# A change to a kernel

A Trainium2 kernel in raw Bass. Each change is traced through the code before it is run; then its result is given, and at the end why.

## The inputs

From the reference program:

~~~python
D_MODEL = 1024
BATCH = 1
SEQ = 256
DEPTH = 2
GRID_W = 64
CTX_LEN = 256
HEAD_DIM = 64
MIX_WIDTH = D_MODEL
A_HEADS = 6
A_KV = 2
A_WINDOW = 128
A_BLOCK = 128
B_HEADS = 4
B_KV = 2
B_BLOCK = 128
C_HEADS = 6
NA_KH = 8
NA_KW = 16
D_FF = 2816
ROPE_THETA = 10000.0
EPS = 1e-6
N_MOD = 9
NEG = -1e30
KV_WIDTHS = (A_KV, A_KV, B_KV, B_KV, C_HEADS, C_HEADS)
W_IN_COLS = MIX_WIDTH + sum(KV_WIDTHS) * HEAD_DIM
DEPTH_2 = 1
RWKV_HEADS = 8
RWKV_HEAD_DIM = 64
RWKV_DIM = RWKV_HEADS * RWKV_HEAD_DIM
RWKV_W_LORA = 64
RWKV_A_LORA = 64
RWKV_G_LORA = 128
RWKV_GN_EPS = 64e-5
MLA_HEADS = 8
MLA_Q_LORA = 256
MLA_KV_LORA = 128
MLA_NOPE_DIM = 64
MLA_ROPE_DIM = 32
MLA_V_DIM = 64
MLA_DIM = MLA_HEADS * MLA_V_DIM
ROPE_BASE = 10000.0
DIFF_HEADS = 4
DIFF_QK_DIM = 64
DIFF_V_DIM = 2 * DIFF_QK_DIM
DIFF_DIM = DIFF_HEADS * DIFF_V_DIM
REL_BUCKETS = 32
REL_MAX_DISTANCE = 128
CONV_WIDTH = 3
N_BRANCHES = 3
Q_BLOCK = 128
NORM_EPS = 1e-6
MLA_COLS = MLA_Q_LORA + MLA_KV_LORA + MLA_ROPE_DIM
def setup_inputs(seed=0):
    out = dict(first_inputs(seed))
    for name, value in second_inputs(seed + 1).items():
        if name != "x":
            out[name + "_2"] = value
    return out
def setup_inputs(seed=0):
    import zlib
    import numpy as np
    out = dict(_drawn_inputs(seed))
    spreads = {}
    factors = {'norm_ffn1': 8.0,
     'norm_mix': 8.0,
     'q_norm_glob': 8.0,
     'k_norm_glob': 8.0,
     'sink_win': 8.0,
     'rpb_nbr': 8.0,
     'norm_ffn2': 8.0,
     'b_gate_2': 2.699,
     'rwkv_w2_2': 38.654,
     'rwkv_a0_2': 5.447,
     'rwkv_k_k_2': 22.506,
     'rwkv_k_a_2': 3.374,
     'rwkv_ln_w_2': 16.006,
     'rwkv_ln_b_2': 36.051,
     'mla_q_norm_2': 8.0,
     'mla_kv_norm_2': 7.249,
     'diff_subln_2': 12.447,
     'ffn_conv_b_2': 13.861,
     'norm_ffn_2': 5.307}
    for name, (base, spread) in spreads.items():
        noise = np.random.default_rng([zlib.crc32(name.encode()), seed]).standard_normal(out[name].shape)
        drawn = base * np.exp(spread * noise) if base else spread * noise
        out[name] = jnp.asarray(drawn.astype(out[name].dtype))
    for name, factor in factors.items():
        out[name] = (out[name] * factor).astype(out[name].dtype)
    return out
~~~

## The kernel

This version passes the check below. Parts that the changes do not touch are left out, as marked.

~~~python
import numpy as np
import concourse.bass as bass
from concourse import mybir
from concourse.alu_op_type import AluOpType as ALU
F32 = mybir.dt.float32
F32R = mybir.dt.float32r
I32 = mybir.dt.int32
ACT = mybir.ActivationFunctionType
AX = mybir.AxisListType
P = 128
D = 1024
KC = D // P
S = 256
T = 2 * S
FF = 2816
FC = FF // P
L1 = 2
HD = 64
NMOD = 9
EPS = 1e-6
NEG = -1e30
SLAB = KC * 2 * P
NBR_ROWS = 4
NBR_COLS = 64
NBR_DR = 2 * NBR_ROWS - 1
# ... lines 26 to 54 left out
def q_columns():
    base = {"win": 0, "glob": 6 * HD, "nbr": 10 * HD}
    cols = []
# ... lines 58 to 72 left out
class Columns:
    def __init__(self):
        self.at, self.n = {}, 0
# ... lines 76 to 78 left out
def vector_columns():
    v = Columns()
    for l in range(L1):
        v.add(("b_ada", l), NMOD * KC)
    for l in range(L1):
# ... lines 84 to 86 left out
        v.add(("k_gain", l), 1)
        v.add(("sink", l), 6)
    v.add("norm_final", KC)
# ... lines 90 to 95 stand in the diff
        v.add(n, 4)
    v.add("mla_q_norm", 2)
    v.add("mla_kv_norm", 1)
    v.add("subln", 1)
    v.add("norm_ffn_2", KC)
    for j in range(3):
        v.add(("conv_w", j), 2 * FC)
    v.add("conv_b", 2 * FC)
# ... lines 104 to 107 left out
VC = vector_columns()
# ... lines 109 to 122 left out
    c.kept = c.n
# ... lines 124 to 134 left out
def constants():
    t = np.zeros((P, CC.n), np.float32)
    def put(name, a):
        a = np.asarray(a, np.float32)
        t[:, CC.at[name]:CC.at[name] + a.shape[1]] = a
    p = np.arange(P)
    put("ident", np.eye(P))
    put("ones", np.ones((P, P)))
    put("half_ones", (p[:, None] // 64 == p[None, :] // 64))
    put("swap", (p[:, None] == (p[None, :] ^ 32)))
    put("fold", np.stack([(p == 32 * q + s) for q in range(4) for s in range(2)], 1))
    tok = np.arange(S)
    inv = (np.float32(10000.0) ** (-np.arange(16, dtype=np.float32) / np.float32(16))).astype(np.float32)
    ang = np.concatenate([(tok // 64).astype(np.float32)[:, None] * inv,
                          (tok % 64).astype(np.float32)[:, None] * inv], 1)
    put("cos", np.cos(ang).T[p % 32])
    put("sin", np.sin(ang).T[p % 32] * np.where(p % 64 < 32, -1.0, 1.0)[:, None])
    q = np.arange(2 * P).reshape(2, P)
    m = np.where(np.abs(q[:, :, None] - tok[None, None, :]) <= 128, 0.0, NEG)
    put("win_mask", m.transpose(1, 0, 2).reshape(P, 2 * S))
    c = p % 64
    start = np.clip(c - 8, 0, NBR_COLS - 16)[:, None]
    kc = np.arange(NBR_COLS)[None, :]
    put("nbr_mask", np.where((kc >= start) & (kc < start + 16), 0.0, NEG))
    put("causal", np.where(p[:, None] >= p[None, :], 0.0, NEG))
    s, tt = (p % CH)[:, None], np.arange(CH)[None, :]
    lev = [(tt // (2 << n) == s // (2 << n)) & (tt // (1 << n) > s // (1 << n)) for n in range(6)]
    put("level", np.concatenate(lev, 1))
    put("strict", s < tt)
    put("incl", s <= tt)
    put("ident64", s == tt)
    put("eps", np.full((P, 1), EPS))
    put("eps_squared", np.full((P, 1), EPS * EPS))
    put("eps64", np.full((P, 1), HD * EPS))
    put("gn_eps", np.full((P, 1), 64e-5))
    put("sub_eps", np.full((P, 1), 1e-5))
    inv2 = (np.float32(10000.0) ** (-np.arange(0, MR, 2, dtype=np.float32) / np.float32(MR))).astype(np.float32)
    put("inv_freq", inv2[p % 16][:, None])
    put("rope_sign", np.where(p % 32 < 16, -1.0, 1.0)[:, None])
    return t
def bucket_starts():
    n = np.arange(0, 256)
    nf = np.maximum(n, 1).astype(np.float32)
    large = 16 + (np.log(nf / np.float32(16)) / np.float32(np.log(8.0)) * 16).astype(np.int32)
# ... lines 179 to 196 stand in the diff
    at = L1 * ADA_PANELS * P * ADA_TILES * P
    g, j = 0, ADA_FIRST
    for p in out:
# ... lines 200 to 206 stand in the diff
PHASE = {p.name: p for p in PHASES}
def panel_array(name, inp):
    def tiles(w, cols=None):
        w = np.asarray(w)
        if cols is not None:
            w = w[:, cols]
        k, n = w.shape
        return w.reshape(k // P, P, n // P, P).transpose(2, 1, 0, 3)
    def pairs(t):
        n, p, k, c = t.shape
        return t.reshape(n // 2, 2, p, k, c).transpose(0, 2, 1, 3, 4).reshape(n // 2, p, 2 * k, c)
    def wide(w, cols, width):
        w = np.asarray(w)[:, cols]
        n = w.shape[1] // width
        t = w.reshape(KC, P, n, width).transpose(2, 1, 0, 3)
# ... lines 222 to 229 stand in the diff
    if kind in ("down1", "down2"):
        t = tiles(inp[f"w_ffn{kind[4]}_down"][l])
        return t.reshape(KC, P, 2, 11, P).transpose(0, 2, 1, 3, 4).reshape(16, P, 11, P)
    if kind == "in":
        of = dict(zip("qkv", (q_columns(),) + kv_columns()))
        return pairs(tiles(inp["w_in"][l], sum([of[x][P * c:P * c + P] for x, c in IN_TILES], [])))
    if kind == "out":
        t = tiles(np.asarray(inp["w_out"][l])[q_columns(), :])[:, :, ATT, :]
# ... lines 238 to 264 left out
def lay_out(inp):
    stream = np.empty(STREAM_SIZE, np.float32)
    for l in range(L1):
        a = panel_array(("ada", l), inp)
        stream[l * a.size:(l + 1) * a.size].reshape(a.shape)[...] = a
    for p in PHASES:
        a = panel_array(p.name, inp)
# ... lines 272 to 277 stand in the diff
    def put_rows(name, v):
        v = np.asarray(v).reshape(1, -1)
        vec[:, VC.at[name]:VC.at[name] + v.shape[1]] = v
    for l in range(L1):
        put(("b_ada", l), inp["b_ada"][l])
        for n in ("norm_ffn1", "norm_mix", "norm_ffn2"):
            put((n, l), inp[n][l])
        put(("q_gain", l), inp["q_norm_glob"][l], 2)
# ... lines 286 to 300 left out
    def fm(x):
        x = np.asarray(x)
        return x.T.reshape(-1, P, x.shape[0]).transpose(1, 0, 2)
    uq = np.asarray(inp["mla_w_uq_2"][0]).reshape(2, P, MH, MN + MR).transpose(1, 0, 2, 3)
    half = MR // 2
    uq = np.concatenate([uq, uq[..., MN + half:], uq[..., MN:MN + half]], 3)
    ukv = np.asarray(inp["mla_w_ukv_2"][0]).reshape(P, MH, 2, MN).transpose(0, 2, 1, 3)
    small = np.concatenate([
        uq.reshape(P, -1), ukv.reshape(P, -1),
        np.concatenate([np.asarray(inp["rwkv_w2_2"][0]), np.asarray(inp["rwkv_a2_2"][0])], 0),
# ... lines 311 to 317 stand in the diff
        "pos_row": np.ascontiguousarray(np.broadcast_to(pos, (P, S))),
        "pos_col": np.ascontiguousarray(pos.reshape(2, P).T),
    }
# ... lines 321 to 324 left out
class Engine:
    def __init__(self, nc, queue, name):
        self.q, self.sem, self.n, self.seen = queue, nc.alloc_semaphore(name), 0, {}
    def after(self, *marks):
        for m in marks:
            if m is None:
                continue
            if isinstance(m, list):
                self.after(*m)
                continue
            sem, value = m
            if self.seen.get(sem.name, 0) < value:
                self.q.wait_ge(sem, value)
                self.seen[sem.name] = value
    def do(self, instruction):
        self.n += 1
        instruction.then_inc(self.sem, 1)
        return (self.sem, self.n)
    def last(self):
        return (self.sem, self.n) if self.n else None
class Count:
    def __init__(self, base, step=0, reg=None):
        self.base, self.step, self.reg = base, step, reg
    def plus(self, n):
        v = self.base + n
        return v if self.reg is None else self.reg * self.step + v
    def of(self, table):
        v = table[self.base]
        return v if self.reg is None else self.reg * (table[self.base + self.step] - v) + v
    def static(self):
        return self.reg is None
    def times(self, n):
        return Count(self.base * n, self.step * n, self.reg)
class Stream:
    def __init__(self, nc, e, source, buffers):
        self.nc, self.e, self.source = nc, e, source
        self.raw, self.hi, self.lo = buffers
        self.s_raw = [nc.alloc_semaphore(f"panel_loaded_{i}") for i in range(2)]
        self.s_hi = nc.alloc_semaphore("weights_hi_done")
        self.s_lo = nc.alloc_semaphore("weights_lo_done")
        self.s_ada = nc.alloc_semaphore("ada_panel_multiplied")
        self.s_pe = nc.alloc_semaphore("panel_multiplied")
# ... lines 367 to 373 stand in the diff
            self.there.setdefault(kind, []).append(count[slot])
            self.before.setdefault(kind, []).append(held[slot])
            held[slot] = (self.s_ada if kind == "ada" else self.s_lo, n + 1)
        self.s_first = [nc.alloc_semaphore(f"first_ada_panel_loaded_{j}") for j in range(ADA_FIRST)]
        for kind in (self.slot, self.there, self.before):
# ... lines 379 to 387 stand in the diff
        before = self.before[kind][n.base]
        if before is not None:
            values = [b[1] if b else None for b in self.before[kind]]
            sp.wait_ge(before[0], n.of(values))
        at = k.times(size).plus(offset)
        sp.dma_start(self.raw[slot][:, 0:tiles * P], self.source[bass.ds(at, size)].rearrange("(p n) -> p n", p=P))\
            .then_inc(self.s_raw[slot], 16)
    def load_first(self, j, dst):
        size = P * ADA_TILES * P
# ... lines 397 to 421 stand in the diff
        a, v = self.e.A.q, self.e.V.q
        s = Count(ph.first + j.base, j.step, j.reg)
        raw, to, n = self.raw[self.slot["own"][s.base]], s.base % 2, ph.tiles * P
        a.wait_ge(self.s_raw[self.slot["own"][s.base]], s.of(self.there["own"]))
        if not s.static() or s.base >= 2:
            a.wait_ge(self.s_pe, s.plus(-1))
        a.activation(self.hi[to][:, 0:n], raw[:, 0:n], ACT.Copy).then_inc(self.s_hi, 1)
# ... lines 429 to 431 left out
    def split_piece(self, ph, k, piece):
        a, v = self.e.A, self.e.V
        g = ph.first + k
        slot, to, half = self.slot["own"][g], g % 2, ph.tiles * P // 2
        cols = slice(half * (piece // 2), half * (piece // 2) + half)
        if piece == 0:
            a.q.wait_ge(self.s_raw[slot], self.there["own"][g])
            if g >= 2:
                a.q.wait_ge(self.s_pe, g - 1)
            self.first_half = a.do(a.q.activation(self.hi[to][:, cols], self.raw[slot][:, cols], ACT.Copy))
        elif piece == 2:
            a.q.activation(self.hi[to][:, cols], self.raw[slot][:, cols], ACT.Copy).then_inc(self.s_hi, 1)
# ... lines 444 to 455 left out
    def split_hi(self, ph, k, i):
        a, g, cols = self.e.A, ph.first + k, self.quarter(ph, i)
        slot, to = self.slot["own"][g], g % 2
        if i == 0:
            a.q.wait_ge(self.s_raw[slot], self.there["own"][g])
            a.q.wait_ge(self.s_pe, g - 1)
# ... lines 462 to 467 left out
    def split_lo(self, ph, k, i):
        v, g, cols = self.e.V, ph.first + k, self.quarter(ph, i)
        slot, to = self.slot["own"][g], g % 2
# ... lines 471 to 478 left out
    def run(self, name, multiply, evacuate, finish=None, ppg=1, loop=True, second=None, third=None, early=False, ahead=False):
        ph = PHASE[name]
        k = PHASES.index(ph)
        after = PHASES[k + 1] if k + 1 < len(PHASES) else None
# ... lines 483 to 486 left out
        def group(m):
# ... lines 488 to 494 left out
            lag = not m.static() or m.base >= 1
# ... lines 496 to 501 left out
            for part in range(ppg):
                nxt = Count(m.base * ppg + part + 1, m.step * ppg, m.reg)
                if nxt.static() and nxt.base == 1 and early:
                    pass
                elif not nxt.static() or nxt.base < ph.n:
                    self.split(ph, nxt)
# ... lines 508 to 526 stand in the diff
                                                  mybir.EngineType.DVE]) as i:
                for u in range(body):
                    group(Count(2 + u, body, i))
            for m in range(2 + body * rounds, n_groups):
# ... lines 531 to 535 left out
        done = Count(ph.first + ph.n)
        if second:
            second(Count(m - 1), (g0 + m - 1) % 2)
            third(Count(m - 1), (g0 + m - 1) % 2)
        if ahead:
# ... lines 541 to 548 stand in the diff
        if finish:
            finish(Count(m), (g0 + m) % 2, Count(g0 + m))
        self.groups += n_groups
def build(nc, ins, out):
    class e:
        pass
    e.T = Engine(nc, nc.tensor, "pe_done")
    e.A = Engine(nc, nc.scalar, "act_done")
    e.V = Engine(nc, nc.vector, "dve_done")
    e.G = Engine(nc, nc.gpsimd, "pool_done")
# ... lines 559 to 565 stand in the diff
    wlo = [sb(f"wlo{i}", [P, SLAB], F32R) for i in range(2)]
    H_AT = (nc.sbuf_base + 31) // 32 * 32
    h = sb("h", [P, KC, T])
    u_hi = sb("u_hi", [P, KC, T], F32R)
    u_lo = sb("u_lo", [P, KC, T], F32R)
    gates = nc.alloc_sbuf_tensor_at("gates", [P, 3 * KC, T], F32, offset=H_AT)[:, :, S:T]
    sil = [sb(f"sil{i}", [P, T]) for i in range(2)]
    prod = [sb(f"prod{i}", [P, T]) for i in range(2)]
    ssq = sb("ssq", [P, T])
    mod = sb("mod", [P, 2, L1 * NMOD * KC])
    mod_a = sb("mod_a", [P, L1, 3, 2, KC])
    mod_g = sb("mod_g", [P, L1, 3, 2, KC])
    arena_size = FC * T * 4 * 2
    ARENA_AT = (nc.sbuf_base + 31) // 32 * 32
    sb("arena", [P, arena_size // 4])
    bank_pairs = [nc.alloc_psum_tensor(f"bank{i}", [P, 1024], F32) for i in range(4)]
    banks = [bank_pairs[i // 2][:, 512 * (i % 2):512 * (i % 2) + 512] for i in range(8)]
    tables = [None, CC.kept]
    def cst(name, width=P, k=0):
        o = CC.at[name] + k
        if o >= CC.kept:
            return tables[0][:, o - tables[1]:o - tables[1] + width]
# ... lines 588 to 593 stand in the diff
            self.at = 0
        def new(self, name, shape, dt=F32):
            size = int(np.prod(shape[1:])) * 4
            t = nc.alloc_sbuf_tensor_at(name, shape, dt, offset=ARENA_AT + self.at)
            self.at += (size + 31) // 32 * 32
            assert self.at <= arena_size, (name, self.at, arena_size)
            return t
    s_vec, s_const, s_tok = [nc.alloc_semaphore(n) for n in ("vectors_loaded", "constants_loaded", "tokens_loaded")]
    st = Stream(nc, e, ins["stream"], (raw, whi, wlo))
    ar = Arena()
    first_ada = [ar.new(f"first_ada{j}", [P, SLAB]) for j in range(ADA_FIRST)]
    sp = nc.sync
    sp.dma_start(vec[:, :], ins["vec"]).then_inc(s_vec, 16)
    for j in range(2):
        st.load_first(j, first_ada[j][:, :])
    sp.dma_start(h[:, :, :], ins["tokens"]).then_inc(s_tok, 16)
    sp.dma_start(const[:, :], ins["const"][:, 0:CC.kept]).then_inc(s_const, 16)
    for j in range(2, 6):
        st.load_first(j, first_ada[j][:, :])
    st.load("own", Count(0), Count(0), PHASES[0].offset, PHASES[0].tiles)
# ... lines 614 to 619 stand in the diff
    pool = e.G
# ... lines 621 to 627 stand in the diff
            o = (l * 6 + hh) * NBR_DR
            pool.q.dma_start(stage[o:o + NBR_DR, pad:pad + RPB_W],
                             ins["rpb"][l, hh, 7 - (NBR_ROWS - 1):7 + NBR_ROWS, :]).then_inc(s_rpb, 16)
            n_rpb += 16
    pool.q.wait_ge(s_rpb, n_rpb)
    copies = skew[0:NBR_COLS * rows * SKEW].rearrange("(c r n) -> r c n", c=NBR_COLS, r=rows)
    source = stage[:, :].rearrange("r (o n) -> r o n", o=1)
    for i in range(8):
        pool.after((st.s_ada, ADA_FIRST + 2 + i))
        pool.q.dma_start(copies[:, 8 * i:8 * i + 8, :], source.to_broadcast([rows, 8, SKEW])).then_inc(s_rpb, 16)
# ... lines 638 to 645 left out
    s_row = nc.alloc_semaphore("mod_rows_copied")
    s_fold = nc.alloc_semaphore("mod_rows_folded")
    s_mod = nc.alloc_semaphore("mod_biased")
# ... lines 649 to 651 left out
    ada_done = [0]
    def ada_fold(x):
        pe.q.wait_ge(s_row, x.plus(1))
        if not x.static() or x.base >= 1:
            pe.q.wait_ge(s_mod, x.plus(0))
        for c in range(2):
            r = pe.q.matmul(banks[7][:, 8 * c:8 * c + 8], row[:, c * P:(c + 1) * P], cst("fold", 8), start=True, stop=True)
        r.then_inc(s_fold, 1)
        dve.q.wait_ge(s_fold, x.plus(1))
        at_ = x.times(KC).plus(0)
        bias = vec[:, bass.ds(at_ + VC.at[("b_ada", 0)], KC)].rearrange("p (o q c) -> p o q c", o=1, c=2)
# ... lines 663 to 675 stand in the diff
            for q in range(4):
                r = pe.q.matmul(banks[6][32 * q:32 * q + 32, 0:256], csil[:, 2 * k + i, :],
                                weights[:, i * D + q * 256:i * D + q * 256 + 256],
                                start=(k == 0 and i == 0), stop=(k == ADA_PART - 1 and i == 1))
        r.then_inc(st.s_ada, 1)
        if k == ADA_PART - 1:
            dve.q.wait_ge(st.s_ada, j.plus(1))
            if not x.static() or x.base >= 1:
                dve.q.wait_ge(s_fold, x.plus(0))
            dve.q.tensor_copy(row, banks[6][:, 0:256]).then_inc(s_row, 1)
    def ada_last(j):
        if (j + 1) % ADA_PART == 0:
            ada_fold(Count((j + 1) // ADA_PART - 1))
        ada_done[0] = (j + 1) // ADA_PART
    def ada_panels_first(start, end):
        pe.after((s_vec, 16), c_ready)
        for j in range(start, end):
            pe.q.wait_ge(st.s_first[j], 16)
            if j == ADA_PART:
# ... lines 695 to 714 stand in the diff
        dve.after(mods_ready[0])
    s_sq = nc.alloc_semaphore("square_done")
    s_ss = nc.alloc_semaphore("square_added")
# ... lines 718 to 720 left out
    def add_square(c, n, count=None, weighted=None):
# ... lines 722 to 737 left out
    def last_squares(n, marks, count=None, weighted=None, then=None):
# ... lines 739 to 744 left out
        for part, mark in enumerate(marks):
# ... lines 746 to 758 left out
    def norm_scale(n, twice=False, then=None):
# ... lines 760 to 775 left out
        for x in parts:
            pe.after(*(squared if x == 1 and twice else [squared[x]]))
            act.after(pe.do(sums(x, tmp, False, True)))
            r = act.do(act.q.activation(inv[:, x, :], banks[4 + x][:, 0:2], ACT.Sqrt, scale=1.0 / D,
                                        bias=cst("eps_squared" if x == 1 and twice else "eps", 1)))
# ... lines 781 to 801 left out
    def norm(streams, coeff, then, twice=False, rd=None):
        rd = rd or norm_scale(streams * S, twice, then)
        scale_bank = [banks[5 if twice else 4], banks[5]]
        ph = PHASE[then] if then else None
# ... lines 806 to 831 left out
        def narrow_hi(g, par, marks):
            done = []
            for i, (c, s) in enumerate(g):
                act.after(marks[i], free[par])
                B = coeff(c, s)[1]
                done.append(act.do(act.q.activation(u_hi[columns(c, s)], sil[par][:, i * S:i * S + S], ACT.Identity,
                                                    bias=B if B is not None else 0.0)))
            return done
        def narrow_lo(g, par, done):
            for i, (c, s) in enumerate(g):
                dve.after(done[i])
                B = coeff(c, s)[1]
# ... lines 844 to 847 left out
        def wide_hi(g, par, marks):
            act.after(marks[0], free[par])
            for i, (c, s) in enumerate(g):
                A, B = coeff(c, s)
# ... lines 852 to 860 left out
        before = None
        for x, g in enumerate(groups):
# ... lines 863 to 868 left out
            before = (narrow_lo if slim else wide_lo, g, par, done)
# ... lines 870 to 885 left out
    def pair_products(par, slot, x, n, ready=None):
# ... lines 887 to 898 left out
    def tile_of(slot, t, width=P):
# ... lines 900 to 903 left out
    s_sil = nc.alloc_semaphore("gate_activated")
    s_hh = nc.alloc_semaphore("hidden_hi_done")
    s_hl = nc.alloc_semaphore("hidden_lo_done")
# ... lines 907 to 922 left out
    def gate_up(name, n, ready, x, hidden):
        h0 = hidden_count[0]
        first = [ready]
        def multiply(par, part, slot):
            return pair_products(par, slot, x, n, first.pop() if first else None)
        def evacuate(m, par, G, done):
            k = Count(h0 + m.base, m.step, m.reg)
            act.q.wait_ge(st.s_pe, at(done))
            if not G.static() or G.base >= 2:
                act.q.wait_ge(st.s_ev, G.plus(-1))
            act.q.activation(sil[par][:, 0:n], banks[2 * par][:, 0:n], ACT.Silu).then_inc(s_sil, 1)
# ... lines 934 to 938 left out
        st.run(name, multiply, evacuate, finish_hidden(n, hidden, h0), early=name != ("up1", 0), ahead=True)
        hidden_count[0] += FC
    def down(name, n, gates, hidden, then, weight=None):
# ... lines 942 to 952 left out
        def evacuate(m, par, G, done):
            dve.q.wait_ge(st.s_pe, at(done))
# ... lines 955 to 963 left out
        st.run(name, multiply, evacuate, ppg=2, early=True)
# ... lines 965 to 994 left out
    step = top.new("bucket_step", [P, 3 * P])
# ... lines 996 to 998 left out
    top.at = arena_size - MAP_BYTES
    prow = top.new("pos_row", [P, S], I32)
    def bias_map():
        s_pos = nc.alloc_semaphore("positions_loaded")
# ... lines 1003 to 1009 stand in the diff
        z = pool.do(pool.q.tensor_tensor(steps[:, :, 1:NBUCKET], table[:, :, 1:NBUCKET], table[:, :, 0:NBUCKET - 1],
                                     ALU.subtract))
        for qt in range(2):
# ... lines 1013 to 1032 left out
    ada_last(ADA_FIRST - 1)
    mod_scales(0, 0)
    for l in range(L1):
        last = l == L1 - 1
        ready = norm(2, mod_coeff(l, 0), ("up1", l)) if l else norm(2, mod_coeff(l, 0), None, rd=first_scale)
        gate_up(("up1", l), T, ready, u, hidden)
        if l == 0:
# ... lines 1040 to 1049 stand in the diff
        ar = Arena()
        q_at = ARENA_AT + ar.at
        qT = ar.new(f"qT{l}", [P, QCHUNKS, qn])
        k_at = ARENA_AT + ar.at
        kT = ar.new(f"kT{l}", [P, KCHUNKS, T])
        vt = ar.new(f"v{l}", [P, 4, 5 * P])
        tab = ar.new(f"tables{l}", [P, CC.at["causal"] - CC.kept])
# ... lines 1057 to 1067 left out
        s_tab = nc.alloc_semaphore(f"tables_loaded{l}")
        pool.q.dma_start(tab[:, :], ins["const"][:, CC.kept:CC.at["causal"]]).then_inc(s_tab, 16)
        tab_ready = (s_tab, 16)
        s_nbr = nc.alloc_semaphore(f"nbr_bias_loaded{l}")
# ... lines 1072 to 1076 left out
        for half in range(2):
            for hh in range(6):
                o = (l * 6 + hh) * NBR_DR * SKEW + NBR_COLS - 1
                src = skew[o:o + NBR_COLS * pitch].rearrange("(c n) -> c n", n=pitch)[:, 0:NBR_DR * SKEW]
                src = src.rearrange("c (r j) -> c r j", j=SKEW)[:, :, 0:NBR_COLS]
                dst = nbr[64 * half:64 * half + 64, hh, half:half + NBR_DR, :]
                pool.q.dma_start(dst, src).then_inc(s_nbr, 16)
# ... lines 1084 to 1089 stand in the diff
        rms = sb(f"rms{l}", [P, 24])
        half_cols = cst("half_ones").rearrange("p (a b) -> p a b", b=64)[:, :, 0]
        squares = {("q", 3): prod[0], ("q", 4): prod[1], ("k", 1): sil[0]}
        spread = sil[1]
        v_feat, rope_tmp = diag, prod[0][:, 0:S]
        at_tile = {x: i for i, x in enumerate(IN_TILES)}
        in_first, out_first = PHASE[("in", l)].first, PHASE[("out", l)].first
# ... lines 1097 to 1112 left out
        def in_tile(i):
# ... lines 1114 to 1118 left out
            step = 2 if n == T else 4
            for kc in range(KC):
                r = three(bank[:, 0:n], tile_of(g % 2, (i % 2) * KC + kc), chunk_of(u, kc, 0, n), kc == 0, kc == KC - 1)
                if kc == KC - 1 and i % 2 == 1:
                    r.then_inc(st.s_pe, 1)
# ... lines 1124 to 1134 left out
            waiting.append(tile_out(kind, c, n, j, bank, (st.s_pe, g + 1) if i % 2 else half_done))
        def first_tiles():
# ... lines 1137 to 1139 left out
            for kc in range(KC):
                pe.after(ready[kc])
                first = three(places[0][1][:, 0:n[0]], tile_of(in_first % 2, kc), chunk_of(u, kc, 0, n[0]), kc == 0, kc == KC - 1)
# ... lines 1143 to 1146 left out
            second.then_inc(st.s_pe, 1)
# ... lines 1148 to 1181 left out
        def head_sums():
# ... lines 1183 to 1191 left out
            def evacuate():
                act.after(done)
                nq = 2 * (qn // P)
                for x in range(2):
                    q_root = act.do(act.q.activation(rms[:, 8 * x:8 * x + nq], bank[:, 8 * x:8 * x + nq], ACT.Sqrt,
                                                     bias=cst("eps64", 1), scale=1.0))
# ... lines 1198 to 1244 left out
        def out_tile(i):
# ... lines 1246 to 1250 left out
            step = 2 if qn == T else 4
            for k in range(4):
# ... lines 1253 to 1255 left out
                if k == 3 and i % 4 == 3:
                    r.then_inc(st.s_pe, 1)
# ... lines 1258 to 1279 left out
        def flush():
            while waiting:
# ... lines 1282 to 1327 left out
        def scores(i):
            c, stream, qt = units[i]
# ... lines 1330 to 1338 left out
        def exponentials(i):
            c, stream, qt = units[i]
# ... lines 1341 to 1345 left out
            bias = None
            if stream == 0 and kind == "win":
                bias, left = cst("win_mask", S, qt * S).rearrange("p (o n) -> p o n", o=1).to_broadcast([P, 2, S]), b[:, :, 0:S]
                dve.after(tab_ready)
            if stream == 0 and kind == "nbr":
                dve.after(prepared["nbr"])
                first = NBR_DR - NBR_ROWS - 2 * qt
                h0_ = 2 * (c - 5)
                bias = nbr[:, h0_:h0_ + 2, first:first + NBR_ROWS, :].rearrange("p h r c -> p h (r c)")
# ... lines 1355 to 1376 left out
        def normalise(i):
            c, stream, qt = units[i]
# ... lines 1379 to 1388 left out
        def transposes(i, s):
            c, stream, qt = units[i]
# ... lines 1391 to 1407 left out
        def values(i):
            if i % 2 == 0:
                return
            c, stream, _ = units[i]
# ... lines 1412 to 1421 left out
        def split_y(i):
            if i % 2 == 0:
                return
            c, stream, _ = units[i]
            col = slice(stream * S, stream * S + S)
# ... lines 1427 to 1434 left out
        for i in range(len(units) + 4):
            here = min(i, len(units) - 1)
# ... lines 1437 to 1451 left out
                split_y(i - 4)
            fill(1.5 * share)
            if i == len(units):
# ... lines 1455 to 1481 stand in the diff
    act.after((st.s_ev, st.groups))
    pe.after((st.s_ev, st.groups))
    ar = Arena()
# ... lines 1485 to 1488 left out
    s_tab2, s_wag, s_row_pos = [nc.alloc_semaphore(n) for n in ("tables_2_loaded", "w_a_g_loaded", "pos_row_loaded")]
    tab2_ready, wag_ready, pr_ready = (s_tab2, 16), (s_wag, 16), (s_row_pos, 16)
    def second_block_tables():
        sp.wait_ge(*hidden_free)
        sp.dma_start(prow[:, :], ins["pos_row"]).then_inc(s_row_pos, 16)
        sp.dma_start(wag[:, :], ins["small"][:, SM_WA:SM_N]).then_inc(s_wag, 16)
        sp.dma_start(tab[:, :], ins["const"][:, CC.at["causal"]:CC.n]).then_inc(s_tab2, 16)
    first = []
# ... lines 1497 to 1522 left out
    def place(name, shape, at_, dt=F32):
        return nc.alloc_sbuf_tensor_at(name, shape, dt, offset=ARENA_AT + at_)
# ... lines 1525 to 1538 left out
    s_side = nc.alloc_semaphore("side_panel_evacuated")
# ... lines 1540 to 1551 left out
    def side_quarter(n, q):
        name, k = side_list[n]
        g = PHASE[name].first + k
        slot, b = g % 2, q // 2
# ... lines 1556 to 1570 left out
        if q == 3:
            r.then_inc(st.s_pe, 1)
    def side_evac(n):
        name, k = side_list[n]
        act.q.wait_ge(st.s_pe, PHASE[name].first + k + 1)
# ... lines 1576 to 1791 left out
    def part(t, c, k, hp):
# ... lines 1793 to 1873 left out
    for n in range(1, 6):
# ... lines 1875 to 1889 left out
        for t_, first_bank in ((Tm, 2), (TT, 4))[final:]:
            for j in range(2):
                cols = slice(512 * j, 512 * j + 512)
# ... lines 1893 to 1903 left out
    s_small = nc.alloc_semaphore("uq_ukv_loaded")
    pool.after(tmt, mt_copied, level_added)
    pool.q.dma_start(smalls[:, :], ins["small"][:, 0:SM_WA]).then_inc(s_small, 16)
# ... lines 1907 to 2008 left out
    def group_norm():
# ... lines 2010 to 2014 left out
        for i in range(2):
            cols = slice(512 * i, 512 * i + 512)
# ... lines 2017 to 2058 left out
    def causal_attention(name, units, score, prepare, n_maps, pv, stat, free, probs, probs_t, twin, before):
# ... lines 2060 to 2071 left out
        def exponentials(i):
# ... lines 2073 to 2079 left out
            for m in range(n_maps):
# ... lines 2081 to 2084 left out
                ex = act.do(act.q.activation(probs[i % N_PROBS][:, m, 0:nk], bank[:, 0:nk], ACT.Exp, bias=st_[:, m:m + 1],
                                             accum_out=st_[:, 2 + m:3 + m]))
# ... lines 2087 to 2204 left out
    def diff_norm():
# ... lines 2206 to 2216 left out
        rows = diff_squares[:, :, :].rearrange("p c (t f) -> p (c t) f", f=P)
# ... lines 2218 to 2278 left out
    s_br = nc.alloc_semaphore("branch_merged")
# ... lines 2280 to 2288 left out
    s_gate = nc.alloc_semaphore("gate_activated_2")
    def branch_evac(m, par, G, done):
        c = m.base
        act.q.activation(by_branch[:, :, c, :], by_branch[:, :, c, :], ACT.Sigmoid).then_inc(s_gate, 1)
        dve.q.wait_ge(st.s_pe, at(done))
# ... lines 2294 to 2309 left out
    def wo_evac(m, par, G, done):
        dve.q.wait_ge(st.s_pe, at(done))
# ... lines 2312 to 2331 left out
    s_cu, s_cv, s_tap, s_cs, s_cp = [nc.alloc_semaphore(n) for n in (
        "conv_in_copied", "conv_last_tap", "conv_tap", "conv_gate_activated", "conv_product")]
    h0 = hidden_count[0]
# ... lines 2335 to 2341 stand in the diff
            act.q.wait_ge(s_tap, m.times(4).plus(-4))
            act.q.wait_ge(s_cp, m.plus(-1))
        for b in range(2):
            act.q.activation(cu[par][:, b, 2:S + 2], banks[2 * par + b][:, 0:S], ACT.Copy)
        for b in range(2):
            r = act.q.activation(cv[par][:, b, :], banks[2 * par + b][:, 0:S], ACT.Identity,
                                 scale=vdyn(("conv_w", 2), m, b), bias=vdyn("conv_b", m, b))
        r.then_inc(st.s_ev, 1)
        dve.q.wait_ge(st.s_ev, G.plus(1))
        for tap in (1, 0):
            for b in range(2):
                if tap == 0:
                    dve.q.wait_ge(s_tap, m.times(4).plus(1 + b))
# ... lines 2355 to 2357 left out
    def up_product(m, par):
        act.q.wait_ge(s_tap, m.times(4).plus(3))
        act.q.activation(sil[par][:, 0:S], cv[par][:, 0, :], ACT.Silu).then_inc(s_cs, 1)
        dve.q.wait_ge(s_cs, m.plus(1))
        dve.q.wait_ge(s_tap, m.times(4).plus(4))
        if not m.static() or m.base >= 2:
            dve.q.wait_ge(s_hh, Count(h0 + m.base, m.step, m.reg).plus(-1))
# ... lines 2365 to 2383 left out
    def down2_evac(m, par, G, done):
        dve.q.wait_ge(st.s_pe, at(done))
# ... lines 2386 to 2391 left out
        add_square(at(m), S, count=k)
# ... lines 2393 to 2397 left out
    s_out = nc.alloc_semaphore("result_stored")
# ... lines 2399 to 2403 left out
def kernel(**inputs):
# ... lines 2405 to 2408 left out
    ins = {k[3:]: nc.dram_tensor(k, a.shape, mybir.dt.from_np(a.dtype), kind="ExternalInput").ap()
# ... lines 2410 to 2415 left out
~~~

## The check

Each version is built for the chip and then run in the instruction-level simulator with its race detector on. The run must end, and the outputs must be finite and agree with the reference within bounds. A version can fail by a data race, a semaphore race, a deadlock, NaN or inf, wrong values, a read of memory that it has not written, or a refusal by the build. The simulator fills memory that was never written with NaN and refuses most reads of bytes that still belong to an earlier tile. The race detector takes semaphore waits and drains, with what follows from them, as order. Queue order serves between TensorE's matmuls and transposes, except in the row-tile case below; on another engine it does not order a compute instruction's write after an earlier compute instruction's read, whatever the distance. It also counts as data races, when nothing orders them, two engines on one PSUM bank and 32-partition quadrant, reads included; two matmuls from different row tiles of one tiling mode into one bank and quadrant; and two Pool instructions in which different Q7 cores both read or both write the same 16 partitions, the cores being counted from each operand's start partition. A wait on an engine's compute instruction covers its earlier compute instructions. Most reads of SBUF or PSUM bytes last written under another tensor's name are refused, padding included.

## Change 1, to the kernel above

~~~diff
--- before.py
+++ after.py
@@ -90,6 +90,7 @@
     v.add("c", KC)
     v.add("c_ctx", KC)
     v.add("norm_mix_2", KC)
+    v.kept = v.n
     v.add("b_gate_2", 3 * KC)
     v.add("mu", 14)
     for n in ("w0", "a0", "k_k", "k_a", "r_k", "ln_w", "ln_b"):
@@ -179,18 +180,23 @@
     b = np.where(n < 16, n, np.minimum(large, NBUCKET - 1))
     return [int(n[b >= k][0]) for k in range(1, NBUCKET)]
 class Phase:
-    def __init__(self, name, n, tiles, mod=0):
-        self.name, self.n, self.tiles, self.mod = name, n, tiles, mod
+    def __init__(self, name, n, tiles, ada=()):
+        self.name, self.n, self.tiles, self.ada = name, n, tiles, tuple(ada)
+    def ada_below(self, k):
+        return sum(a < k for a in self.ada)
 ADA_TILES = 16
 ADA_PANELS = 36
 ADA_FIRST = 8
 ADA_PART = 4
+UP_BODY = 4
 def phases():
     out = []
     for l in range(L1):
-        m = 1 - l
-        out += [Phase(("up1", l), FC, 16, FC * m), Phase(("down1", l), 16, 11, 14 * m), Phase(("in", l), 9, 16),
-                Phase(("out", l), 4, 16), Phase(("up2", l), FC, 16, FC * m), Phase(("down2", l), 16, 11, 6 * m)]
+        up = [k for k in range(1, FC) if k % UP_BODY or k >= FC - 4]
+        down = range(0, 14, 2)
+        out += [Phase(("up1", l), FC, 16, up), Phase(("down1", l), 16, 11, () if l else down), Phase(("in", l), 9, 16),
+                Phase(("out", l), 4, 16), Phase(("up2", l), FC, 16, () if l else up),
+                Phase(("down2", l), 16, 11, () if l else down[:-1])]
     out += [Phase("rwkv_in", 7, 16), Phase("diff_in", 6, 16), Phase("mla_in", 2, 16),
             Phase("gate_in", 12, 16), Phase("branch", 8, 12), Phase("w_o", 4, 16),
             Phase("up_2", FC, 16), Phase("down_2", 16, 11)]
@@ -200,7 +206,7 @@
         p.offset, p.first, p.first_ada = at, g, j
         at += p.n * P * p.tiles * P
         g += p.n
-        j += p.mod
+        j += len(p.ada)
     assert j == L1 * ADA_PANELS
     return out, at
 PHASES, STREAM_SIZE = phases()
@@ -222,8 +228,10 @@
         return t.reshape(n, P, KC * width // P, P)
     kind, l = name if isinstance(name, tuple) else (name, 0)
     if kind == "ada":
-        w = np.asarray(inp["w_ada"][l]).reshape(ADA_PART, 2, P, NMOD, D)
-        return w.transpose(3, 0, 2, 1, 4).reshape(ADA_PANELS, P, ADA_TILES, P)
+        w = np.asarray(inp["w_ada"][l])
+        rows = w.reshape(ADA_PART, 2, P, NMOD, D).transpose(3, 0, 2, 1, 4).reshape(ADA_PANELS, P, ADA_TILES, P)
+        cols = w.reshape(D, ADA_PANELS, 2, P).transpose(1, 3, 2, 0).reshape(ADA_PANELS, P, ADA_TILES, P)
+        return np.concatenate([rows[:ADA_FIRST], cols[ADA_FIRST:]], 0) if l == 0 else cols
     if kind in ("up1", "up2"):
         f = "ffn" + kind[2]
         return np.concatenate([tiles(inp[f"w_{f}_gate"][l]), tiles(inp[f"w_{f}_up"][l])], 2)
@@ -272,6 +280,7 @@
         assert a.shape == (p.n, P, p.tiles, P), (p.name, a.shape)
         stream[p.offset:p.offset + a.size].reshape(a.shape)[...] = a
     vec = np.zeros((P, VC.n), np.float32)
+    c_rows = np.stack([np.asarray(inp[n]).reshape(-1) for n in ("c", "c_ctx")])
     def put(name, v, repeat=1):
         v = np.tile(np.asarray(v).reshape(-1), repeat).reshape(-1, P).T
         vec[:, VC.at[name]:VC.at[name] + v.shape[1]] = v
@@ -311,7 +320,9 @@
         np.asarray(inp["rwkv_g2_2"][0])], 1)
     pos = np.asarray(inp["positions_2"]).reshape(-1).astype(np.int32, copy=False)
     return {
-        "stream": stream, "vec": vec, "const": constants(),
+        "stream": stream, "vec": np.ascontiguousarray(vec[:, :VC.kept]), "const": constants(),
+        "vec_2": np.ascontiguousarray(vec[:, VC.kept:]),
+        "c_rows": np.ascontiguousarray(np.broadcast_to(c_rows, (P, 2, D))),
         "tokens": np.concatenate([fm(inp["x"][0]), fm(inp["ctx"][0])], 2),
         "rpb": np.ascontiguousarray(inp["rpb_nbr"]),
         "small": np.ascontiguousarray(small),
@@ -367,7 +378,7 @@
         self.s_ev = nc.alloc_semaphore("group_evacuated")
         self.groups = 0
         self.slot, self.there, self.before = {}, {}, {}
-        held, count = [None, None], [0, 0]
+        held, count = [None, (self.s_ada, ADA_FIRST)], [0, 0]
         def place(kind, n, slot):
             count[slot] += 16
             self.slot.setdefault(kind, []).append(slot)
@@ -379,9 +390,9 @@
             kind["ada"] = [None] * ADA_FIRST
         for ph in PHASES:
             for k in range(ph.n):
-                place("own", ph.first + k, 0 if k < ph.mod else k % 2)
-                if k < ph.mod:
-                    place("ada", ph.first_ada + k, 1)
+                place("own", ph.first + k, 0 if ph.ada else k % 2)
+                if k in ph.ada:
+                    place("ada", ph.first_ada + ph.ada_below(k), 1)
     def load(self, kind, n, k, offset, tiles):
         sp, size = self.nc.sync, P * tiles * P
         slot = self.slot[kind][n.base]
@@ -397,25 +408,36 @@
         self.nc.sync.dma_start(dst, self.source[j * size:(j + 1) * size].rearrange("(p n) -> p n", p=P))\
             .then_inc(self.s_first[j], 16)
     def load_rest(self, second_block):
+        def ada_panel(ph, k, step):
+            if k.base in ph.ada:
+                j = Count(ph.first_ada + ph.ada_below(k.base), step, k.reg)
+                self.load("ada", j, j, 0, ADA_TILES)
+        before = None
         for ph in PHASES:
+            body = UP_BODY if ph.ada and ph.n == FC else 2
+            step = ph.ada_below(2 + body) - ph.ada_below(2)
             def panel(k):
                 if ph is not PHASES[0] or not k.static() or k.base > 0:
                     self.load("own", Count(ph.first + k.base, k.step, k.reg), k, ph.offset, ph.tiles)
-                if k.base < ph.mod:
-                    j = Count(ph.first_ada + k.base, k.step, k.reg)
-                    self.load("ada", j, j, 0, ADA_TILES)
-            lead = 2 if ph.mod in (0, ph.n) else ph.mod + 2
-            loops = (ph.n - lead) // 2 if ph.n >= 6 else 0
+                if k.base > 0:
+                    ada_panel(ph, Count(k.base - 1, k.step, k.reg), step)
+                elif before is not None:
+                    ada_panel(before, Count(before.n - 1), 0)
+            lead = min(ph.n, 2 + (body > 2))
+            loops = (ph.n - lead) // body if ph.n >= 6 else 0
+            while any((k - 1 in ph.ada) != (k - 1 - body in ph.ada) for k in range(lead + body, lead + body * loops)):
+                loops -= 1
             for k in range(lead if loops else ph.n):
                 panel(Count(k))
             if ph.name == "rwkv_in":
                 second_block()
             if loops:
                 with self.nc.sync.Fori(0, loops) as i:
-                    for k in range(2):
-                        panel(Count(lead + k, 2, i))
-                for k in range(lead + 2 * loops, ph.n):
+                    for k in range(body):
+                        panel(Count(lead + k, body, i))
+                for k in range(lead + body * loops, ph.n):
                     panel(Count(k))
+            before = ph
     def panels_done(self, name):
         return PHASE[name].first + PHASE[name].n
     def split(self, ph, j):
@@ -508,19 +530,21 @@
                 elif after is not None:
                     self.split(after, Count(0))
                 panel = Count(ph.first + m.base * ppg + part, m.step * ppg, m.reg)
-                if m.base * ppg + part < ph.mod:
-                    j = Count(ph.first_ada + m.base * ppg + part, m.step * ppg, m.reg)
-                    self.ada(j, lag or part > 0)
                 pe.wait_ge(self.s_lo, panel.plus(1))
                 if part == 0 and (not G.static() or G.base >= 2):
                     pe.wait_ge(self.s_ev, G.plus(-1))
                 multiply(par, part, panel.base % 2).then_inc(self.s_pe, 1)
             if lag and finish:
                 finish(prev, 1 - par, prevG)
-        body = ADA_PART if ph.mod == ph.n and ppg == 1 else 2
+            if m.base == 1 and name in self.rows:
+                self.rows[name]()
+            for k in range(m.base * ppg, m.base * ppg + ppg):
+                if k in ph.ada:
+                    self.ada(Count(ph.first_ada + ph.ada_below(k), step, m.reg))
+        body = UP_BODY if ph.ada and ppg == 1 else 2
         rounds = (n_groups - 4) // body
-        alike = ph.mod <= 2 * ppg or ph.mod >= (2 + body * rounds) * ppg
-        if loop and rounds >= 2 and alike:
+        step = ph.ada_below((2 + body) * ppg) - ph.ada_below(2 * ppg)
+        if loop and rounds >= 2:
             for m in range(2):
                 group(Count(m))
             with self.nc.Fori(0, rounds, engines=[mybir.EngineType.PE, mybir.EngineType.Activation,
@@ -541,8 +565,6 @@
             for piece in (0, 1, 2, 3):
                 self.split_piece(after, 1, piece)
         evacuate(Count(m), (g0 + m) % 2, Count(g0 + m), done)
-        if ph.mod:
-            self.ada_last(ph.first_ada + ph.mod - 1)
         if second:
             second(Count(m), (g0 + m) % 2)
             third(Count(m), (g0 + m) % 2)
@@ -559,7 +581,10 @@
     pe, act, dve = e.T, e.A, e.V
     def sb(name, shape, dt=F32):
         return nc.alloc_sbuf_tensor(name, shape, dt)
-    vec = sb("vec", [P, VC.n])
+    vec = sb("vec", [P, VC.kept])
+    c_row_at = (nc.sbuf_base + 31) // 32 * 32
+    c_row = sb("c_row", [P, D])
+    vec_2 = nc.alloc_sbuf_tensor_at("vec_2", [P, VC.n - VC.kept], F32, offset=c_row_at)
     const = sb("const", [P, CC.kept])
     raw = [sb(f"raw{i}", [P, SLAB]) for i in range(2)]
     whi = [sb(f"whi{i}", [P, SLAB], F32R) for i in range(2)]
@@ -588,6 +613,8 @@
         return const[:, o:o + width]
     def vcol(name, k=0, width=1):
         o = VC.at[name] + k
+        if o >= VC.kept:
+            return vec_2[:, o - VC.kept:o - VC.kept + width]
         return vec[:, o:o + width]
     class Arena:
         def __init__(self):
@@ -614,6 +641,7 @@
     for j in range(6, ADA_FIRST):
         st.load_first(j, first_ada[j][:, :])
     loaded = [(s_vec, 16), (s_const, 16), (s_tok, 16)]
+    s_vec2 = nc.alloc_semaphore("vectors_2_loaded")
     s_rpb = nc.alloc_semaphore("rpb_moved")
     rows = L1 * 6 * NBR_DR
     skew = nc.dram_tensor("skew", [(NBR_COLS + 1) * rows * SKEW], F32, kind="Internal").ap()
@@ -621,7 +649,11 @@
     stage = sb("rpb_rows", [rows, SKEW])
     pad = (SKEW - 2) // 2 + 1 - RPB_W // 2 - 1
     zeroed = pool.do(pool.q.memset(stage[:, :], 0.0))
+    s_rows = nc.alloc_semaphore("c_rows_loaded")
+    c_ctx_row = nc.alloc_sbuf_tensor_at("c_ctx_row", [P, D], F32, offset=ARENA_AT + arena_size - 4 * D)
     pool.after(zeroed, (st.s_ada, ADA_FIRST))
+    pool.q.dma_start(c_row[:, :], ins["c_rows"][:, 0, :]).then_inc(s_rows, 16)
+    pool.q.dma_start(c_ctx_row[:, :], ins["c_rows"][:, 1, :]).then_inc(s_rows, 16)
     n_rpb = 0
     for l in range(L1):
         for hh in range(6):
@@ -663,13 +695,9 @@
         dve.q.tensor_tensor(mod[:, :, bass.ds(at_, KC)].rearrange("p s (q c) -> p s q c", c=2),
                             banks[7][:, 0:16].rearrange("p (c q s) -> p s q c", c=2, q=4),
                             bias.to_broadcast([P, 2, 4, 2]), ALU.add).then_inc(s_mod, 1)
-    def ada_panel(j, weights=None):
+    def ada_panel(j, weights):
         k = j.base % ADA_PART
         x = Count(j.base // ADA_PART, j.step // ADA_PART, j.reg)
-        if weights is None:
-            slot = st.slot["ada"][j.base]
-            weights = raw[slot]
-            pe.q.wait_ge(st.s_raw[slot], j.of(st.there["ada"]))
         if k == 0 and x.base > ada_done[0]:
             ada_fold(Count(x.base - 1, x.step, x.reg))
         for i in range(2):
@@ -695,20 +723,53 @@
                 pe.after((s_const, 16))
                 dve.after((s_vec, 16))
             ada_panel(Count(j), first_ada[j])
-    st.ada, st.ada_last = (lambda j, fold: ada_panel(j)), ada_last
+    c_ctx_psum, unread = bank_pairs[3][:, :], bank_pairs[2][:, :]
+    s_unread = nc.alloc_semaphore("unread_product_written")
+    def ada_dots(j):
+        slot = st.slot["ada"][j.base]
+        dve.q.wait_ge(st.s_raw[slot], j.of(st.there["ada"]))
+        for c in range(2):
+            if j.base > ADA_FIRST or c:
+                dve.q.wait_ge(s_unread, j.times(2).plus(c - 2 * ADA_FIRST))
+            w = raw[slot][:, c * D:(c + 1) * D]
+            for s, (rows, product) in enumerate(((c_row[:, :], unread), (c_ctx_psum, w))):
+                col = j.times(2).plus(c)
+                to = mod[:, s, col:col + 1] if j.static() else mod[:, s, bass.ds(col, 1)]
+                r = dve.q.scalar_tensor_tensor(out=product, in0=w, scalar=1.0, in1=rows, op0=ALU.mult, op1=ALU.mult,
+                                               accum_out=to)
+                if s == 0:
+                    r.then_inc(s_unread, 1)
+        r.then_inc(st.s_ada, 1)
+    def rows_first():
+        act.after((s_rows, 32), (s_mod, 2))
+        act.do(act.q.activation(c_row[:, :], c_row[:, :], ACT.Silu))
+        dve.after(act.do(act.q.activation(c_ctx_psum, c_ctx_row[:, :], ACT.Silu)))
+    def rows_again():
+        act.after((s_rows, 48))
+        dve.after(act.do(act.q.activation(c_ctx_psum, c_ctx_row[:, :], ACT.Silu)))
+    st.ada, st.rows = ada_dots, {("up1", 0): rows_first, ("up2", 0): rows_again}
     mods_ready = [None]
+    def mod_biased(l, x, n):
+        o = l * NMOD + x
+        if o < ADA_FIRST // ADA_PART:
+            dve.after((s_mod, ADA_FIRST // ADA_PART))
+            return
+        dve.after((st.s_ada, ADA_PART * (o + n)))
+        here = mod[:, :, o * KC:(o + n) * KC]
+        bias = vcol(("b_ada", l), x * KC, n * KC).rearrange("p (o k) -> p o k", o=1)
+        dve.after(dve.do(dve.q.tensor_tensor(here, here, bias.to_broadcast([P, 2, n * KC]), ALU.add)))
     def mod_part(l, x, s):
         o = (l * NMOD + x) * KC
         return mod[:, s, o:o + KC]
     def mod_scales(l, n):
-        dve.after((s_mod, ada_done[0]))
+        mod_biased(l, 3 * n, 2)
         for s in range(2):
             name = ("norm_ffn1", "norm_mix", "norm_ffn2")[n]
             mods_ready[0] = dve.do(dve.q.scalar_tensor_tensor(
                 out=mod_a[:, l, n, s, :], in0=mod_part(l, 3 * n + 1, s), scalar=1.0, in1=vcol((name, l), 0, KC),
                 op0=ALU.add, op1=ALU.mult))
     def mod_gates(l, n):
-        dve.after((s_mod, ada_done[0]))
+        mod_biased(l, 3 * n + 2, 1)
         for s in range(2):
             mods_ready[0] = dve.do(dve.q.tensor_scalar(mod_g[:, l, n, s, :], mod_part(l, 3 * n + 2, s),
                                                        1.0 if n == 1 else 0.5, None, ALU.mult))
@@ -1003,7 +1064,7 @@
         pool.after(loaded, pool.last())
         pool.q.dma_start(prow[:, :], ins["pos_row"]).then_inc(s_pos, 16)
         pool.q.dma_start(pcol[:, :], ins["pos_col"]).then_inc(s_pos, 16)
-        pool.after((s_pos, 32), (st.s_pe, PHASE[("out", L1 - 1)].first + 2))
+        pool.after((s_pos, 32), (s_vec2, 16), (st.s_pe, PHASE[("out", L1 - 1)].first + 2))
         table = vcol("rel_bias", 0, NBUCKET * DH).rearrange("p (h b) -> p h b", h=DH)
         pool.after(pool.do(pool.q.tensor_copy(bucket[:, 0:S], prow[:, :])))
         pool.after(pool.do(pool.q.tensor_copy(pcolf[:, :], pcol[:, :])))
@@ -1040,10 +1101,13 @@
             mod_gates(0, 0)
             mod_scales(0, 1)
             mod_gates(0, 1)
+        else:
+            mod_gates(1, 1)
+            mod_scales(1, 2)
+            mod_gates(1, 2)
         down(("down1", l), T, mod_gate(l, 0), hidden, ("in", l))
         if l == 0:
             mod_scales(0, 2)
-            mod_gates(0, 2)
         ready = norm(2, mod_coeff(l, 1), ("in", l))
         qn = S if last else T
         streams_q = qn // S
@@ -1084,6 +1148,8 @@
                 n_nbr += 16
         nbr_loaded = (s_nbr, n_nbr)
         if last:
+            pool.after((st.s_ada, L1 * ADA_PANELS))
+            pool.q.dma_start(vec_2[:, :], ins["vec_2"]).then_inc(s_vec2, 16)
             map_ready = bias_map()
         neg_sink = sb(f"neg_sink{l}", [P, 6])
         stat = sb(f"stat{l}", [P, 3, 4, 2])
@@ -1455,27 +1521,30 @@
                 root_table()
         for _ in work:
             pass
+        if l == 0:
+            pool.after((st.s_pe, PHASE[("out", l)].first + PHASE[("out", l)].n))
+            pool.q.dma_start(c_ctx_row[:, :], ins["c_rows"][:, 1, :]).then_inc(s_rows, 16)
         streams = 1 if last else 2
         ready = norm(streams, mod_coeff(l, 2), ("up2", l))
         hid = hidden_s if last else hidden
         gate_up(("up2", l), streams * S, ready, u, hid)
         if l == 0:
-            for n in range(2):
-                mod_scales(1, n)
+            mod_gates(0, 2)
+            mod_scales(1, 0)
             mod_gates(1, 0)
-            mod_gates(1, 1)
         if last:
             both_gains = sb("both_gains", [P, KC])
             dve.do(dve.q.tensor_tensor(both_gains[:, :], vcol("norm_final", 0, KC), vcol("norm_mix_2", 0, KC), ALU.mult))
         down(("down2", l), streams * S, mod_gate(l, 2), hid, "rwkv_in" if last else ("up1", 1), "norm_final" if last else None)
         if l == 0:
-            mod_scales(1, 2)
-            mod_gates(1, 2)
+            mod_scales(1, 1)
     def scaled_rows(gain, rd, chunks=range(KC)):
         dve.after(*rd)
         return [dve.do(dve.q.scalar_tensor_tensor(out=h[:, c, 0:S], in0=h[:, c, 0:S], scalar=vcol(gain, c),
                                                   in1=banks[4][:, 0:S], op0=ALU.mult, op1=ALU.mult))
                 for c in chunks]
+    for engine in (pe, act, dve):
+        engine.after((s_vec2, 16))
     hidden_free = (st.s_pe, PHASE[("down2", L1 - 1)].first + 16)
     ready = norm(1, lambda c, s: (both_gains[:, c:c + 1], None), "rwkv_in", twice=True)
     dve.after((st.s_ev, st.groups))
@@ -2335,7 +2404,8 @@
     first.append(ready)
     def vdyn(name, m, b):
         o = VC.at[name] + b * FC + m.base
-        return vec[:, o:o + 1] if m.static() else vec[:, bass.ds(m.reg * m.step + o, 1)]
+        o -= VC.kept
+        return vec_2[:, o:o + 1] if m.static() else vec_2[:, bass.ds(m.reg * m.step + o, 1)]
     def up_evac(m, par, G, done):
         act.q.wait_ge(st.s_pe, at(done))
         if not m.static() or m.base >= 2:
~~~

### Trace

1. Hunks in order.
   - `v.kept`, `vec_2`: vec splits before `b_gate_2`.
   - `Phase.ada`: sets of panel indices.
   - `panel_array`: ada panels from 8 on become column-major.
   - `lay_out`: adds `vec_2` and `c_rows`.
   - `Stream`: `held[1]` starts at `(s_ada, 8)`, and own panels use slot 0 in phases with ada.
   - `load_rest`: the ada panel of k-1 is loaded after own panel k, with body 4 or 2.
   - `run`: `self.ada` moves to the end of the group, and the `rows` hook is new.
   - `build`: `c_row` shares bytes with `vec_2`, `c_ctx_row` is at the arena end, `s_rows` and `s_vec2` are new, and `ada_dots` runs on VectorE using banks 4-7.
   - `mod_biased`: adds the bias in place. The mod calls are reordered.
   - `vdyn`: reads `vec_2`.

2. Panel count. `up` keeps k=1,2,3,5,6,7,9,10,11,13,14,15,17 and 18..21, which is 17. `down` has 7 and `down[:-1]` has 6. Layer 0 gives 17+7+17+6=47 and layer 1 gives 17, so 64. With ADA_FIRST=8 that makes 72 = L1*ADA_PANELS, and the assert holds.

3. Loops of `run`.
   - Up: `rounds=(22-4)//4=4` covers m=2..17. Bodies 2,3,4,5 have ada, ada, none, ada, as do 14,15,16,17. `step=ada_below(6)-ada_below(2)=4-1=3`, matching three panels per trip. The static tail 18..21 has all four.
   - Down: 8 groups give two rounds of two, so panels 4..11. The even ones have ada, and step is 4-2=2. At base m=2, k=4 gives `ada_below`=2; on the next trip k=8 gives 4. These agree.

4. Loops of `load_rest`.
   - Up: lead 3, loops 4, k=3..18, so k-1=2..17. The pattern repeats by four, with step 3.
   - Down1: loops starts at 7. At k=15, k-1=14 is absent while 12 is present, so loops becomes 6 and the compare ends at k-1=12 against 10, both present. Down2: 12 is absent, so loops becomes 5. Step is 1 per two panels.
   - The last ada panel of an up phase is loaded by the next phase's `panel(0)` through `before`.

5. Can the queues block each other? Own k+1 in slot 0 waits for `s_lo` of own k. Ada k then waits for `s_ada` of the previous ada panel. VectorE in group k does the low split of k+1 and then `ada_dots(k)`. Sync issues own k+1, then ada k, and neither needs VectorE work that stands behind ada k. The last group splits `after` panel 0, loaded before ada 21. No cycle appears.

6. `s_ada` increments. TensorE gives 1..8 and VectorE gives 9..72, one per panel, on `r` of c=1, s=1. Do they mix? `rows_first` runs at m=1 before the first ada and has `act.after((s_rows, 32), (s_mod, 2))`, then `dve.after(...)`. `s_mod` 2 follows the folds of all eight first panels, so the orders are disjoint. Pool waits on thresholds of a monotone count.

7. `s_unread`. For j=8, c=0 there is no wait, and c=1 waits for 16+1-16=1. For j=9, c=0 waits for 2. For j=71, c=1 waits for 127, with 127 earlier increments. Each wait is exact and orders successive writes of `unread`.

8. Operands. With s=0, both inputs are in SBUF and the output is fp32 in PSUM banks 4-5. With s=1, in0 is SBUF `w`, in1 is PSUM banks 6-7, and the output is SBUF `w`. That is one PSUM tensor input at most, as the Trainium skill's PSUM page requires, and the PSUM output is 4-byte. All start on partition 0.

9. Values. `cols` is `w.reshape(D,36,2,P).transpose(1,3,2,0)`, so partition p, tile c, holds column 256j+128c+p over all D rows. The dot goes to `mod[:, s, 2j+c]`, and the bias uses `at = x*KC`. `rows_first` applies Silu to both rows. These are consistent.

10. `c_ctx_row` takes the last 4096 bytes of a 90112-byte arena. The first ada panels end at 65536, so the initial load is clear of them. It is read at m=1, and VectorE waits for that read. The second load waits for the `out` products; the attention tensors' positions there are left out.

11. `c_row` becomes `vec_2` only after `pool.after((st.s_ada, 72))`, and that mark is the last dot, which covers the s=0 reads before it. Consumers wait for `s_vec2`. That closes.

12. Now the pair inside one c. For s=0, `in0=w, out=unread`: VectorE reads `raw[slot][:, c*D:(c+1)*D]`. For s=1, `out=product` with `product = w`: VectorE writes the same 4096 bytes per partition. What stands between them? `s_unread` is incremented on s=0, but its next wait is at the top of the next c iteration, ahead of that iteration's s=0. For j=8, c=0 the stream is: wait on s_raw, STT reading w, STT writing w. No wait or drain lies between.

13. Does queue order close it? The check orders a VectorE write after an earlier VectorE read only by a wait or drain. The Trainium skill's VectorE page says an instruction that is not held can start before the previous one has finished. The in-place overlap within s=1 itself is exact and elementwise, so it is harmless. The overlap with the read of s=0 is unordered. It recurs for both c, in all 64 panels, static or looped.

14. Remaining places. `mod_biased` waits for `s_ada`, and its in-place add is one instruction followed by `dve.after`. The next DMA into slot 1 waits for `s_ada`, after the last write of w. Uses of banks 4-7 by the norms lie partly in left-out lines and stay undecided.

15. Weighing. The counts, layout and semaphore thresholds hold. The fault certain on every schedule is the write of `w` by s=1 after the unwaited read of `w` by s=0, first met at panel 8 in group 1 of the first up phase. The values would likely still come out right, so the forecast is that the race detector stops the run on SBUF `raw1`.

Verdict before the run: it fails with a data race (chance of passing: 17 in 100).

### Result

The version deadlocked.

~~~text
DeadlockException: Deadlock detected!
simulate(): machine quiescent with 25 timeline(s) still parked — deadlock:
  core 0 I-17924: parked on SemWait { wait: SyncWait { sync_type: semaphore, id: 110, ant_name: Some("weights_lo_done"), wait_mode: sem_ge_imm, wait_value: Some(91), wait_reg: None }, receive_overhead_ns: 0 }
  core 0 I-6216: parked on SemWait { wait: SyncWait { sync_type: semaphore, id: 111, ant_name: Some("ada_panel_multiplied"), wait_mode: sem_ge_imm, wait_value: Some(56), wait_reg: None }, receive_overhead_ns: 7 }
  core 0 I-6246: parked on SemWait { wait: SyncWait { sync_type: semaphore, id: 102, ant_name: Some("dve_done"), wait_mode: sem_ge_imm, wait_value: Some(363), wait_reg: None }, receive_overhead_ns: 29 }
[cut]
~~~

## Trying a fix

The message is cut and names no engines. Its 56 on `ada_panel_multiplied` matches `mod_scales(1, 1)` after layer 0's `down2`: `mod_biased(1, 3, 2)` has o=12 and waits for 4*(12+2)=56. By step 2's counts only 8+17+7+17+6=55 panels are multiplied by then. Panel 55 belongs to k=1 of `("up1", 1)`, and its `ada_dots` stands behind this wait in VectorE's own queue. The 91 on `weights_lo_done` is the low split of own panel 90, likewise behind it; Sync's load of panel 91 needs that count. The 363 on `dve_done` is likely a reader of later VectorE work. The change's reordered call set this off. A repair must take the scales after panel 55 and before layer 1's mixing norm: the `else` branch after `gate_up(("up1", 1))` does. The other printed calls need 12, 20, 24 of 25; 32 of 32; 36, 44, 48 of 49; 60, 68, 72 of 72.

~~~diff
--- before.py
+++ after.py
@@ -1103,4 +1103,5 @@
             mod_gates(0, 1)
         else:
+            mod_scales(1, 1)
             mod_gates(1, 1)
             mod_scales(1, 2)
@@ -1537,6 +1538,4 @@
             dve.do(dve.q.tensor_tensor(both_gains[:, :], vcol("norm_final", 0, KC), vcol("norm_mix_2", 0, KC), ALU.mult))
         down(("down2", l), streams * S, mod_gate(l, 2), hid, "rwkv_in" if last else ("up1", 1), "norm_final" if last else None)
-        if l == 0:
-            mod_scales(1, 1)
     def scaled_rows(gain, rd, chunks=range(KC)):
         dve.after(*rd)
~~~

At the new place all 72 panels stand earlier in VectorE's queue, so the wait for 56 can be met, and each slice of `mod` still gets its bias once, before `norm(2, mod_coeff(1, 1), ...)`. No memory or semaphore is added. The risk is what the deadlock hid: the reuse of `c_row` as `vec_2`, the second block, and the trace's read and write of `w`, which that run did not report though many panels had passed. A pass is more likely than not. Chance of passing: 72 in 100.

The patched version passed the check.

The pass confirms the cause and the patch cures it; the patched version was not run on a chip. Two sentences of the try need correcting. "The change's reordered call set this off" names only half: the change put 17 panels, 55 to 71, into `("up1", 1)`, where all 64 later panels used to belong to layer 0, and it moved `mod_scales(1, 1)` later, but not behind the first of those 17. And of the 72 panels only the last 64 stand in VectorE's queue; TensorE multiplies the first eight. No wait is added and the panel sets stay whole. It gives up only the early place of layer 1's mixing scales, now taken between `up1` and `down1`. That the split of own panel 90 stands "likewise behind it" rests partly on left-out lines, as does the reading of 363. The printed thresholds show no other place to mend.

## Why change 1 failed

What decides is arithmetic in the code plus queue order: the Trainium skill's PSUM page calls the VectorE queue strict FIFO, so a wait there cannot be met by an increment that only a later VectorE instruction makes. Before the change, `mod_scales` waited for `(s_mod, ada_done[0])`, a count that followed the folds already issued, so the threshold could not run ahead of the work. A chip would hang too (not run).

The trace in hindsight. Step 14 went wrong: "`mod_biased` waits for `s_ada`" was taken as protection, and the threshold was never compared with the count reached at that call, though step 2 already held the numbers. Step 15 repeated the fault with "The counts, layout and semaphore thresholds hold": the threshold 56 does not hold against the 55 panels issued. Step 5's "No cycle appears" covered only slots and splits, and step 6 checked that the count is monotone, not that it can be reached. The moved `mod_*` calls were named in step 1 and then not traced.

Step 12 is right that no wait or drain is written between the read of `w` and the write of `w` in `ada_dots`. Step 13 concluded that the overlap is unordered, and step 15 made it a certain race. The patched version keeps those lines unchanged and passes, so this claim was wrong for the check. What satisfied the detector is not shown by the printed lines or the message, and the chip's behaviour there is not run.

To carry over. When an in-order engine waits for a count that it raises itself, and a change moves the producing work or the wait, compute each wait threshold at its call site. Compare it with the increments that can arrive without passing that wait: those issued before it on that queue, and those of other engines that do not depend on it. A correct grand total does not show that each intermediate count is reached.
